# A change to a kernel

A Trainium2 kernel in Tile. Each change is traced through the code before it is run; then its result is given, and at the end why.

## The inputs

From the reference program:

~~~python
D_MODEL = 1024
BATCH = 1
SEQ = 1024
DEPTH = 1
DEC_BATCH = 1
DEC_SEQ = 32
PAST_LEN = 2048
CHUNK = 64
QBLK = 128
PE_DIM = 256
DA_HEADS = 4
DA_HD = 64
DA_VD = 2 * DA_HD
RT_HEADS = 4
RT_KD = 128
RT_VD = 128
D_FF = 2816
CONV_W = 3
N_BUCKETS = 32
MAX_DIST = 128
EPS = 1e-6
ROPE_BASE = 10000.0
DA_Q = DA_HEADS * 2 * DA_HD
DA_K = DA_HEADS * 2 * DA_HD
DA_V = DA_HEADS * DA_VD
RT_Q = RT_HEADS * RT_KD
RT_K = RT_HEADS * RT_KD
RT_V = RT_HEADS * RT_VD
RT_G = RT_HEADS * RT_VD
IN_WIDTHS = (DA_Q, DA_K, DA_V, RT_Q, RT_K, RT_V, RT_G, D_MODEL, D_MODEL)
D_IN = DA_Q + DA_K + DA_V + RT_Q + RT_K + RT_V + RT_G + 2 * D_MODEL
kernel_name = "diffattn_retention_parallel_streaming_encoder"
_first_inputs = setup_inputs
_narrow_inputs = setup_inputs
~~~

The reference program's inputs, by name, type and shape:

~~~text
x_prompt: float32 [1, 1024, 1024]
x_sample: float32 [1, 32, 1024]
p_prompt: float32 [1, 1, 1024, 256]
p_sample: float32 [1, 1, 32, 256]
cache_k: float32 [1, 1, 2048, 4, 128]
cache_v: float32 [1, 1, 2048, 4, 128]
state_ret: float32 [1, 1, 4, 128, 128]
state_conv: float32 [1, 1, 2, 2816]
rel_bias: float32 [32, 4]
g_mix: float32 [1, 1024]
w_in: float32 [1, 1024, 5632]
g_q: float32 [1, 64]
g_k: float32 [1, 64]
lam_q1: float32 [1, 64]
lam_k1: float32 [1, 64]
lam_q2: float32 [1, 64]
lam_k2: float32 [1, 64]
g_da: float32 [1, 128]
g_rt: float32 [1, 128]
w_bd: float32 [1, 512, 1024]
w_br: float32 [1, 512, 1024]
w_o: float32 [1, 1024, 1024]
g_ffn: float32 [1, 1024]
w_g: float32 [1, 1024, 2816]
w_u: float32 [1, 1024, 2816]
conv_w: float32 [1, 3, 2816]
conv_b: float32 [1, 2816]
w_d: float32 [1, 2816, 1024]
g_pe: float32 [1, 1024]
w_pe: float32 [1, 256, 1024]
w_pg: float32 [1, 1024, 1024]
~~~

## The kernel

This version passes the check below. Parts that the changes do not touch are left out, as marked.

~~~python
from contextlib import ExitStack
import numpy as np
import concourse.bass as bass
# ... lines 4 to 10 stand in the diff
AF = mybir.ActivationFunctionType
ALU = mybir.AluOpType
AX = mybir.AxisListType
SEQ, DEC, D, PAST, FF, PED = 1024, 32, 1024, 2048, 2816, 256
T = SEQ + DEC
H = 4
KD = D // 128
NT = SEQ // 128
NF = FF // 128
NKT = PAST // 128
CW = 352
CHUNKS = [(i * CW, CW) for i in range(T // CW)]
EPS = 1e-6
# ... lines 24 to 30 stand in the diff
    c = np.zeros((128, NC_CONST), np.float64)
    i = np.arange(128)
# ... lines 33 to 38 stand in the diff
    scale = 128.0 ** -0.5
    for h in range(H):
# ... lines 41 to 59 left out
    hot = np.zeros((32, 384), np.float32)
# ... lines 61 to 64 left out
def layer_kernel(ctx: ExitStack, tc: tile.TileContext, I, O):
    nc = tc.nc
    V, S, PE, G = nc.vector, nc.scalar, nc.tensor, nc.gpsimd
    def pool(name, bufs=1, stack=ctx, **kw):
        return stack.enter_context(tc.tile_pool(name=name, bufs=bufs, **kw))
    dram = pool("scratch", space=bass.MemoryType.DRAM)
    const = pool("const")
    wp = pool("wp")
    mp = pool("mp")
# ... lines 74 to 78 left out
    d_xT = dram.tile([KD * 128, T], F32, name="d_xT")
    d_od = dram.tile([H * 128, T], F32, name="d_od")
    d_or = dram.tile([H * 128, T], F32, name="d_or")
    d_gt = dram.tile([2 * KD * 128, T], F32, name="d_gt")
    d_b = dram.tile([H, 384], F32, name="d_b")
    def load(out, in_):
        nc.sync.dma_start(out=out, in_=in_)
    def store(out, in_):
        G.dma_start(out=out, in_=in_)
    def gt(n=512):
        return pg.tile([128, 512], F32, name="gt", tag="g")[:, :n]
    def st(n=512):
        return ps_.tile([128, 512], F32, name="st", tag="s")[:, :n]
# ... lines 92 to 102 stand in the diff
        V.tensor_scalar(out=v, in0=ss, scalar1=scale, scalar2=eps, op0=ALU.mult, op1=ALU.add)
        V.tensor_scalar(out=y.bitcast(I32), in0=v.bitcast(I32), scalar1=-0.5, scalar2=MAGIC,
                        op0=ALU.mult, op1=ALU.add)
        for _ in range(3):
            V.scalar_tensor_tensor(out=t, in0=y, scalar=-0.5, in1=y, op0=ALU.mult, op1=ALU.mult)
# ... lines 108 to 140 stand in the diff
            if len(src.shape) == 3:
                k = src.shape[1]
                load(raw.rearrange("p (k c) -> p k c", k=k)[:, :, o:o + w], src)
# ... lines 144 to 159 left out
    def w_unit(w, cols, kt=KD):
        halves = []
        for h0 in range(0, kt, 4):
            pcs, o = [], 0
            for c0, wd in cols:
                pcs.append((o, wd, w[h0 * 128:(h0 + 4) * 128, c0:c0 + wd].rearrange("(k p) c -> p k c", p=128)))
                o += wd
            halves.append(split_w(pcs))
        def get(k):
            return halves[k // 4]((k % 4) * 256, 256)
        return get
# ... lines 171 to 173 left out
    def mm3(ps, ws, xs, first=True, last=True):
# ... lines 175 to 180 left out
    def split_x(hi, lo, src, scale=None):
# ... lines 182 to 188 left out
    def fm(get, j, xs, c0, n, out_pool=None):
        ps = gt(n)
        ks = range(len(xs))
        mm3(ps, [tuple(a[:, j * 128:(j + 1) * 128] for a in get(k)) for k in ks],
            [tuple(a[:, c0:c0 + n] for a in xs[k]) for k in ks])
        return ps
    def act_pair(pl, tag, bufs):
        return tuple(pl.tile([128, T], F32R, name="apair", tag=tag, bufs=bufs) for _ in range(2))
    def bcast_rows(dst, r):
        for b0 in range(0, T, 512):
            n = min(512, T - b0)
            ps = mt()
            for o in range(0, n, 128):
                k = min(128, n - o)
                t = (b0 + o) // 128
# ... lines 204 to 211 stand in the diff
            return p1.tile([128, T], dt, name="ft", tag="F", bufs=6)
        def ztile():
            return p1.tile([128, 8, 128], F32, name="zt", tag="Z", bufs=3)
        def vtile():
            return p1.tile([128, 8, 128], F32, name="vt", tag="V", bufs=3)
        def ptile():
# ... lines 218 to 305 stand in the diff
        V.memset(zero, 0.0)
        V.tensor_copy(qs_h.rearrange("p h q -> p (h q)"), zero[:, 0:256])
        V.tensor_copy(qs_l.rearrange("p h q -> p (h q)"), zero[:, 0:256])
        ks_h = p1.tile([128, H, 32], F32R, name="ks_h")
# ... lines 310 to 317 stand in the diff
                mm3(ps[0:n, :], [tuple(a[:, t * 128:t * 128 + n] for a in A[k]) for k in range(KD)],
# ... lines 319 to 334 stand in the diff
            for i in range(2):
                sq = ztile()
                V.tensor_tensor(out=sq, in0=z[i], in1=z[i], op=ALU.mult)
                V.tensor_reduce(out=ss[:, i * 16:i * 16 + 16], in_=sq.rearrange("p t (m d) -> p (t m) d", m=2),
                                axis=AX.X, op=ALU.add)
# ... lines 340 to 351 left out
            zz = zs.rearrange("p a (m d) -> p (a m) d", m=2)
            V.tensor_tensor(out=zz, in0=zz, in1=r[0:32, 32:36].unsqueeze(2).to_broadcast([32, 4, 64]), op=ALU.mult)
            zz = zs[:, 1, :].rearrange("p (m d) -> p m d", m=2)
# ... lines 355 to 373 stand in the diff
                    for y in (o, x):
                        V.tensor_tensor(out=kl[y:y + 64, cs], in0=ps[o:o + 64, :],
                                        in1=kh[o:o + 64, cs].bitcast(F32), op=ALU.subtract)
# ... lines 377 to 387 left out
        def v_unit(c0, hp, vsmp, outs):
            v2 = [vtile(), vtile()]
            def evac(t, n, ps):
                if t < 8:
                    for i in range(2):
                        S.activation(v2[i][:, t, :], ps[:, i * 128:i * 128 + 128], AF.Copy, scale=rstd[:, t:t + 1])
# ... lines 394 to 420 stand in the diff
                nw = min(n, 256)
                l = small(4, "l", 4)
                pts = []
                for m in range(2):
                    a, kh, kl = akt[h][m]
                    pcs = [(n - w1, w1)] + ([(0, n - w1)] if n > w1 else [])
                    p = ptile()
                    mx = small(4, "mx", 4)
                    tiles = []
# ... lines 430 to 436 stand in the diff
                                           scale=1.0, scalar=-3e38, accum_out=mx[:, 0:1])
# ... lines 438 to 459 left out
                for b in range(0, t + 1, 4):
                    nb = min(4, t + 1 - b)
                    tp = mt()
                    for i in range(nb):
                        PE.transpose(tp[:, i * 128:i * 128 + 128], p[:, (b + i) * 128:(b + i + 1) * 128], ident)
                    pt = mtile()
# ... lines 466 to 473 stand in the diff
                    PE.transpose(ps[:, i * 128:i * 128 + 128], o[:, b * 4 + i, :], ident)
# ... lines 475 to 482 stand in the diff
                h = 2 * hp + hh
                kth = [ftile(F32R), ftile(F32R)]
                ktl = [ftile(F32R), ftile(F32R)]
# ... lines 486 to 509 left out
            S.activation(P2[1], P2[1], AF.Exp, bias=mx[:, 3:4], accum_out=l[:, 1:2])
            V.tensor_tensor(out=l[:, 0:1], in0=l[:, 0:1], in1=l[:, 1:2], op=ALU.add)
            V.reciprocal(out=l[:, 1:2], in_=l[:, 0:1])
# ... lines 513 to 519 stand in the diff
                if b < 4:
                    vr = ptile().rearrange("p (a b) -> p a b", a=4)
                    load(vr, I["cache_v"][0, 0, b * 512:(b + 1) * 512, 2 * hp:2 * hp + 2, :].rearrange(
# ... lines 523 to 530 left out
                if b == 0:
                    acc = [mt(128), mt(128)]
                for i in range(nb):
                    for hh in range(2):
# ... lines 535 to 550 stand in the diff
            get = w_unit(w_in, [(1536 + h * 128, 128), (2048 + h * 128, 128)])
            out = [ftile(), ftile()]
            for j in range(2):
# ... lines 554 to 560 stand in the diff
                    G.tensor_tensor(out=out[j][:, cs], in0=t1[:, :n], in1=t2[:, :n], op=ALU.add)
            qkr[h] = out
        def gr_unit(hp):
            get = w_unit(w_in, [(3072 + hp * 256, 256)])
            for j in range(2):
# ... lines 566 to 572 stand in the diff
                                           op0=ALU.add, op1=ALU.mult)
                sgr[2 * hp + j] = g
        def ret(h):
            q, k = qkr.pop(h)
            v = vts.pop(h)
            g = sgr.pop(h)
            gam = _gamma(h)
            gq = cst[:, C_V + h:C_V + h + 1]
# ... lines 581 to 586 stand in the diff
                ps = st()
# ... lines 588 to 604 left out
            for b in range(2):
# ... lines 606 to 612 left out
                po = mt()
                for i in range(4):
                    c = b * 4 + i
                    PE.matmul(po[:, i * 128:i * 128 + 128], at[:, i * 128:i * 128 + 128], v[:, c, :],
                              start=True, stop=c == 0)
# ... lines 618 to 625 stand in the diff
            ks = mtile()
            S.activation(ks[0:32, 0:128], ps[0:32, 0:128], AF.Copy, scale=cst[0:32, C_V + 8 + h:C_V + 9 + h])
# ... lines 628 to 642 stand in the diff
                    n = 512
                    for i in range(4):
                        PE.transpose(ps[:, i * 128:i * 128 + 128], o[:, b * 4 + i, :], ident)
                else:
                    n = 32
                    PE.transpose(ps[:, 0:32], os_[:, 0, :], ident[0:32, 0:32])
                ot = mtile()
# ... lines 650 to 686 stand in the diff
                       padded_shape=[128, 1060])
# ... lines 688 to 692 left out
    for nm, src in (("d", d_od), ("r", d_or)):
        for h in range(H):
            hi, lo = o_tile(), o_tile()
            raw = late("Y")
# ... lines 697 to 702 stand in the diff
    for u in range(4):
        gd = w_unit(I["w_bd"][0], [(u * 256, 256)], 4)
        gr = w_unit(I["w_br"][0], [(u * 256, 256)], 4)
        for j in range(2):
# ... lines 707 to 709 left out
            load(tr, d_gt[(KD + m) * 128:(KD + m + 1) * 128, :])
            for c0, n in CHUNKS:
# ... lines 712 to 718 stand in the diff
                split_x(mix[m][0][:, cs], mix[m][1][:, cs], t1[:, :n])
    def norm_of(hs):
        pass
# ... lines 722 to 735 stand in the diff
        ss = small(9, "ss9", 1)
        V.memset(ss, 1.0)
# ... lines 738 to 757 left out
    for u in range(4):
        get = w_unit(I["w_o"][0], [(u * 256, 256)])
        for j in range(2):
            m = u * 2 + j
            xT = late("Y")
            load(xT, d_xT[m * 128:(m + 1) * 128, :])
            hm = late("Ho")
            for c0, n in CHUNKS:
                cs = slice(c0, c0 + n)
# ... lines 767 to 773 stand in the diff
        f.append(fp)
    rb1 = rms_rows(facc)
    cout = const.tile([128, 4, NF], F32, name="cout")
    NB = NF // 2
    sd = {}
    def up(b):
        for j in range(2):
# ... lines 781 to 803 left out
            V.tensor_tensor(out=y[:, 1026:1058], in0=y[:, 1026:1058], in1=rb1[:, SEQ:T], op=ALU.mult)
            hi, lo = (ap_.tile([128, T], F32R, name="sA", tag="A", bufs=16) for _ in range(2))
# ... lines 806 to 822 stand in the diff
                ps = gt(n)
                mm3(ps, [wd[j](m * 128, 128) for j in range(2)],
                    [tuple(a[:, c0:c0 + n] for a in xs[j]) for j in range(2)])
                V.tensor_tensor(out=hT[m][:, c0:c0 + n], in0=hT[m][:, c0:c0 + n], in1=ps, op=ALU.add)
            if fin:
                fin(m)
# ... lines 829 to 832 left out
    ps = mt()
# ... lines 834 to 839 left out
    acc2 = [None]
    def fin(m):
# ... lines 842 to 886 stand in the diff
                    t = b * 4 + i
# ... lines 888 to 904 left out
def kernel(**inputs):
# ... lines 906 to 908 left out
    arrays, ins, outs = {}, {}, {}
# ... lines 910 to 913 left out
        ins[name] = nc.dram_tensor(f"in_{name}", a.shape, mybir.dt.from_np(a.dtype), kind="ExternalInput").ap()
    for name, shape in _OUTS:
        outs[name] = nc.dram_tensor(f"out_{name}", shape, F32, kind="ExternalOutput").ap()
# ... lines 917 to 920 left out
~~~

## The check

Each version is built for the chip and then run in the instruction-level simulator with its race detector on. The run must end, and the outputs must be finite and agree with the reference within bounds. A version can fail by a data race, a semaphore race, a deadlock, NaN or inf, wrong values, a read of memory that it has not written, or a refusal by the build. The simulator fills memory that was never written with NaN and refuses most reads of bytes that still belong to an earlier tile. Tile gives a tile its slot at its first write; tiles of one tag take their slots in the order in which the code first writes them, while other ready work may be reordered; a deadlock over slots is found when the kernel is built. The race detector takes semaphore waits and drains, with what follows from them, as order. Queue order serves between TensorE's matmuls and transposes, except in the row-tile case below; on another engine it does not order a compute instruction's write after an earlier compute instruction's read, whatever the distance. It also counts as data races, when nothing orders them, two engines on one PSUM bank and 32-partition quadrant, reads included; two matmuls from different row tiles of one tiling mode into one bank and quadrant; and two Pool instructions in which different Q7 cores both read or both write the same 16 partitions, the cores being counted from each operand's start partition. A wait on an engine's compute instruction covers its earlier compute instructions. Most reads of SBUF or PSUM bytes last written under another tensor's name are refused, padding included.

## Change 1, to the kernel above

~~~diff
--- before.py
+++ after.py
@@ -4,7 +4,6 @@
 import concourse.tile as tile
 from concourse import mybir
 from concourse._compat import with_exitstack
-from concourse.masks import make_identity
 F32 = mybir.dt.float32
 F32R = mybir.dt.float32r
 I32 = mybir.dt.int32
@@ -24,7 +23,8 @@
 LAM0 = 0.2
 MAGIC = 1597463007.0
 C_RM, C_F, C_V, C_MASK, C_J, C_JS = 0, 512, 576, 590, 846, 974
-NC_CONST = C_JS + 64
+C_ID = C_JS + 64
+NC_CONST = C_ID + 128
 def _gamma(h):
     return 1.0 - 2.0 ** (-5.0 - h)
 def _constants():
@@ -33,6 +33,7 @@
     j = np.arange(256)
     c[:, C_MASK:C_MASK + 256] = np.where((i[:, None] < 64) & (j[None, :] >= 192), -1e30, 0.0)
     c[127 - i, C_J + i] = 1.0
+    c[i, C_ID + i] = 1.0
     for m in range(2):
         q = np.arange(32)
         c[127 - q, C_JS + m * 32 + q] = 1.0
@@ -92,11 +93,18 @@
     def mt(n=512):
         return pm.tile([128, 512], F32, name="mt", tag="m")[:, :n]
     def mtile(n=512, dt=F32):
-        return mp.tile([128, n], dt, name="mtile", tag="M", bufs=4)
+        return mp.tile([128, n], dt, name="mtile", tag="M", bufs=3)
+    def etile():
+        return mp.tile([128, CW], F32, name="etile", tag="E", bufs=3)
     def small(n, name="sm", bufs=6):
         return sp.tile([128, n], F32, name=name, tag=f"{name}{n}", bufs=bufs)
     def copy(out, in_):
         S.activation(out, in_, AF.Copy)
+    def after(ins, other):
+        tc.add_manual_dep(ins.ins, other.ins.name,
+                          mybir.DependencyInfo(mybir.DependencyClass.NoSync, mybir.DependencyReason.DATA),
+                          reason="order")
+        return ins
     def rsqrt(y, ss, n, scale, eps=EPS):
         v = small(n, "rsv", 2)
         t = small(n, "rst", 2)
@@ -108,33 +116,40 @@
             V.tensor_tensor(out=t, in0=t, in1=v, op=ALU.mult)
             V.scalar_tensor_tensor(out=y, in0=t, scalar=1.5, in1=y, op0=ALU.add, op1=ALU.mult)
     ident = const.tile([128, 128], F32, name="ident")
-    make_identity(nc, ident)
+    S.dma_start(out=ident, in_=I["c_cst"][:, C_ID:C_ID + 128])
+    gmix_raw = mtile()[0:8, 0:128]
+    S.dma_start(out=gmix_raw, in_=I["g_mix"].rearrange("o (f p) -> (o f) p", p=128))
     ones = const.tile([128, 1], F32, name="ones")
     V.memset(ones, 1.0)
-    vraw = mtile()
-    load(vraw[0:66, 0:128], I["conv_w"].rearrange("o w (f p) -> (o w f) p", p=128))
-    load(vraw[66:110, 0:128], I["state_conv"].rearrange("o b w (f p) -> (o b w f) p", p=128))
-    load(vraw[0:22, 128:256], I["conv_b"].rearrange("o (f p) -> (o f) p", p=128))
-    for n, nm in enumerate(("g_mix", "g_ffn", "g_pe")):
-        load(vraw[22 + 8 * n:30 + 8 * n, 128:256], I[nm].rearrange("o (f p) -> (o f) p", p=128))
-    load(vraw[46:47, 128:256], I["g_da"])
-    load(vraw[47:48, 128:256], I["g_rt"])
-    load(vraw[48:49, 128:192], I["g_q"])
-    load(vraw[48:49, 192:256], I["g_q"])
-    vps = mt()
-    PE.transpose(vps[:, 0:110], vraw[0:110, 0:128], ident[0:110, 0:110])
-    PE.transpose(vps[:, 128:177], vraw[0:49, 128:256], ident[0:49, 0:49])
     convw = const.tile([128, 110], F32, name="convw")
-    V.tensor_copy(convw, vps[:, 0:110])
     cvec = const.tile([128, 49], F32, name="cvec")
-    V.tensor_copy(cvec, vps[:, 128:177])
     convb = cvec[:, 0:22]
-    gmix, gffn, gpe = cvec[:, 22:30], cvec[:, 30:38], cvec[:, 38:46]
+    gffn, gpe = cvec[:, 30:38], cvec[:, 38:46]
+    gmix = const.tile([128, 8], F32, name="gmix")
     gda = const.tile([128, 3], F32, name="gda")
-    V.tensor_scalar(out=gda[:, 0:1], in0=cvec[:, 46:47], scalar1=1.0 - LAM0, scalar2=None, op0=ALU.mult)
-    V.tensor_scalar(out=gda[:, 1:2], in0=cvec[:, 47:48], scalar1=0.5, scalar2=None, op0=ALU.mult)
-    V.tensor_scalar(out=gda[:, 2:3], in0=cvec[:, 48:49], scalar1=0.125, scalar2=None, op0=ALU.mult)
     g_da, g_rt, g_q = gda[:, 0:1], gda[:, 1:2], gda[:, 2:3]
+    gm_ps = mt(8)
+    PE.transpose(gm_ps, gmix_raw, ident[0:8, 0:8])
+    V.tensor_copy(gmix, gm_ps)
+    def vectors():
+        vraw = mtile()
+        S.dma_start(out=vraw[0:66, 0:128], in_=I["conv_w"].rearrange("o w (f p) -> (o w f) p", p=128))
+        S.dma_start(out=vraw[66:110, 0:128], in_=I["state_conv"].rearrange("o b w (f p) -> (o b w f) p", p=128))
+        S.dma_start(out=vraw[0:22, 128:256], in_=I["conv_b"].rearrange("o (f p) -> (o f) p", p=128))
+        for n, nm in enumerate(("g_mix", "g_ffn", "g_pe")):
+            S.dma_start(out=vraw[22 + 8 * n:30 + 8 * n, 128:256], in_=I[nm].rearrange("o (f p) -> (o f) p", p=128))
+        S.dma_start(out=vraw[46:47, 128:256], in_=I["g_da"])
+        S.dma_start(out=vraw[47:48, 128:256], in_=I["g_rt"])
+        S.dma_start(out=vraw[48:49, 128:192], in_=I["g_q"])
+        S.dma_start(out=vraw[48:49, 192:256], in_=I["g_q"])
+        vps = mt()
+        PE.transpose(vps[:, 0:110], vraw[0:110, 0:128], ident[0:110, 0:110])
+        PE.transpose(vps[:, 128:177], vraw[0:49, 128:256], ident[0:49, 0:49])
+        V.tensor_copy(convw, vps[:, 0:110])
+        V.tensor_copy(cvec, vps[:, 128:177])
+        V.tensor_scalar(out=gda[:, 0:1], in0=cvec[:, 46:47], scalar1=1.0 - LAM0, scalar2=None, op0=ALU.mult)
+        V.tensor_scalar(out=gda[:, 1:2], in0=cvec[:, 47:48], scalar1=0.5, scalar2=None, op0=ALU.mult)
+        V.tensor_scalar(out=gda[:, 2:3], in0=cvec[:, 48:49], scalar1=0.125, scalar2=None, op0=ALU.mult)
     def split_w(pieces, resident=False):
         raw = wp.tile([128, 1024], F32, name="wraw", tag="raw", bufs=2)
         for o, w, src in pieces:
@@ -204,8 +219,19 @@
                 PE.matmul(ps[:, o:o + k], r[0:k, t:t + 1].to_broadcast([k, 128]), ident[0:k, 0:k],
                           start=True, stop=True)
             V.tensor_copy(dst[:, b0:b0 + n], ps[:, :n])
+    rstd_b = const.tile([128, T], F32, name="rstd_b")
     w_in = I["w_in"][0]
     A = [act_pair(ap_, "A", 16) for _ in range(KD)]
+    def gate_unit(u):
+        get = w_unit(w_in, [(3584 + u * 256, 256)])
+        for j in range(2):
+            for c0, n in CHUNKS:
+                ps = fm(get, j, A, c0, n)
+                z = etile()
+                V.tensor_tensor(out=z[:, :n], in0=ps, in1=rstd_b[:, c0:c0 + n], op=ALU.mult)
+                S.activation(z[:, :n], z[:, :n], AF.Tanh, scale=0.5)
+                r0 = (u * 2 + j) * 128
+                store(d_gt[r0:r0 + 128, c0:c0 + n], z[:, :n])
     with ExitStack() as p1s:
         p1 = pool("p1", stack=p1s)
         def ftile(dt=F32):
@@ -218,88 +244,103 @@
             return p1.tile([128, 1024], F32, name="pt", tag="P", bufs=3)
         def otile():
             return p1.tile([128, 8, 128], F32, name="ot", tag="O", bufs=1)
-        cst = p1.tile([128, C_MASK], F32, name="cst")
-        load(cst, I["c_cst"][:, 0:C_MASK])
         ssx = const.tile([128, 9], F32, name="ssx")
         V.memset(ssx, 1.0)
         rstd = const.tile([128, 9], F32, name="rstd")
-        groups = [[0, 1], [2, 3], [4, 5], [6, 7], [8]]
-        for gi, grp in enumerate(groups):
-            xts = []
+        def tok(t):
+            return 128 if t < 8 else 32
+        def qk_weights(h):
+            return w_unit(w_in, [(h * 128, 128), (512 + h * 128, 128)])
+        xts = []
+        for t in range(9):
+            xt = vtile().rearrange("p a b -> p (a b)") if 3 <= t < 6 else ptile()
+            load(xt[0:tok(t), :], I["x_prompt"][0, t * 128:(t + 1) * 128, :] if t < 8 else I["x_sample"][0])
+            xts.append(xt)
+            if t == 1:
+                qk0 = qk_weights(0)
+        for gi, grp in enumerate([[0], [1], [2, 3], [4, 5], [6, 7], [8]]):
             for t in grp:
-                n = 128 if t < 8 else 32
-                xt = ptile()
-                src = I["x_prompt"][0, t * 128:(t + 1) * 128, :] if t < 8 else I["x_sample"][0]
-                load(xt[0:n, :], src)
-                junk = ztile().rearrange("p a b -> p (a b)")
-                S.activation(junk[0:n, :], xt[0:n, :], AF.Square, accum_out=ssx[0:n, t:t + 1])
-                xts.append((xt, n))
-            w = sum(n for _, n in xts)
+                n = tok(t)
+                junk = otile().rearrange("p a b -> p (a b)")
+                S.activation(junk[0:n, :], xts[t][0:n, :], AF.Square, accum_out=ssx[0:n, t:t + 1])
+            w = sum(tok(t) for t in grp)
             c0 = grp[0] * 128
-            for k in range(KD):
-                ps = st(w)
-                for i, (xt, n) in enumerate(xts):
-                    PE.transpose(ps[:, i * 128:i * 128 + n], xt[0:n, k * 128:(k + 1) * 128], ident[0:n, 0:n])
-                xT = mtile()[:, :w]
-                copy(xT, ps)
-                store(d_xT[k * 128:(k + 1) * 128, c0:c0 + w], xT)
-                hi, lo = A[k][0][:, c0:c0 + w], A[k][1][:, c0:c0 + w]
-                V.tensor_scalar(out=hi, in0=ps, scalar1=gmix[:, k:k + 1], scalar2=None, op0=ALU.mult)
-                V.scalar_tensor_tensor(out=lo, in0=ps, scalar=gmix[:, k:k + 1], in1=hi.bitcast(F32),
-                                       op0=ALU.mult, op1=ALU.subtract)
-            if gi == 1:
+            for k0 in range(0, KD, 4):
+                stg = ftile()
+                xs = stg[:, 0:4 * w].rearrange("p (k c) -> p k c", k=4)
+                for k1 in range(0, 4, 2):
+                    ps = st(2 * w)
+                    for kk in range(2):
+                        k = k0 + k1 + kk
+                        for i, t in enumerate(grp):
+                            n = tok(t)
+                            PE.transpose(ps[:, kk * w + i * 128:kk * w + i * 128 + n],
+                                         xts[t][0:n, k * 128:(k + 1) * 128], ident[0:n, 0:n])
+                    copy(stg[:, k1 * w:(k1 + 2) * w], ps)
+                    for kk in range(2):
+                        k = k0 + k1 + kk
+                        x1 = stg[:, (k1 + kk) * w:(k1 + kk + 1) * w]
+                        hi, lo = A[k][0][:, c0:c0 + w], A[k][1][:, c0:c0 + w]
+                        V.tensor_scalar(out=hi, in0=x1, scalar1=gmix[:, k:k + 1], scalar2=None, op0=ALU.mult)
+                        V.scalar_tensor_tensor(out=lo, in0=x1, scalar=gmix[:, k:k + 1], in1=hi.bitcast(F32),
+                                               op0=ALU.mult, op1=ALU.subtract)
+                store(d_xT[k0 * 128:(k0 + 4) * 128, c0:c0 + w].rearrange("(k p) c -> p k c", p=128), xs)
+            if gi == 2:
                 rsqrt(rstd[:, 0:4], ssx[:, 0:4], 4, 1.0 / D)
-            if gi == 4:
+            if gi == 5:
                 rsqrt(rstd[:, 4:9], ssx[:, 4:9], 5, 1.0 / D)
-        rstd_b = p1.tile([128, T], F32, name="rstd_b")
-        bcast_rows(rstd_b, rstd)
+        cst = p1.tile([128, C_MASK], F32, name="cst")
         cosr = p1.tile([128, T], F32, name="cosr")
         sinr = p1.tile([128, T], F32, name="sinr")
-        for i in range(2):
-            load(cosr[64 * i:64 * i + 64, :], I["c_rot"][0:64, :])
-            load(sinr[64 * i:64 * i + 64, :], I["c_rot"][64:128, :])
-        V.tensor_tensor(out=cosr, in0=cosr, in1=rstd_b, op=ALU.mult)
-        V.tensor_tensor(out=sinr[0:64, :], in0=sinr[0:64, :], in1=rstd_b[0:64, :], op=ALU.mult)
-        V.scalar_tensor_tensor(out=sinr[64:128, :], in0=sinr[64:128, :], scalar=-1.0, in1=rstd_b[64:128, :],
-                               op0=ALU.mult, op1=ALU.mult)
+        def rotary_tables():
+            load(cst, I["c_cst"][:, 0:C_MASK])
+            for i in range(2):
+                load(cosr[64 * i:64 * i + 64, :], I["c_rot"][0:64, :])
+                load(sinr[64 * i:64 * i + 64, :], I["c_rot"][64:128, :])
+            bcast_rows(rstd_b, rstd)
+            V.tensor_tensor(out=cosr, in0=cosr, in1=rstd_b, op=ALU.mult)
+            V.tensor_tensor(out=sinr[0:64, :], in0=sinr[0:64, :], in1=rstd_b[0:64, :], op=ALU.mult)
+            V.scalar_tensor_tensor(out=sinr[64:128, :], in0=sinr[64:128, :], scalar=-1.0, in1=rstd_b[64:128, :],
+                                   op0=ALU.mult, op1=ALU.mult)
+            V.scalar_tensor_tensor(out=sgn, in0=cst[:, C_V + 13:C_V + 14], scalar=nlam,
+                                   in1=cst[:, C_V + 12:C_V + 13], op0=ALU.mult, op1=ALU.add)
         gk = p1.tile([128, 64], F32, name="gk")
-        load(gk, I["g_k"].to_broadcast([128, 64]))
-        lamv = mtile()[:, 0:256].rearrange("p (a b) -> p a b", a=4)
-        for i, nm in enumerate(("lam_q1", "lam_k1", "lam_q2", "lam_k2")):
-            load(lamv[:, i, :], I[nm].to_broadcast([128, 64]))
-        lamp = mtile()[:, 0:128].rearrange("p (a b) -> p a b", a=2)
-        V.tensor_tensor(out=lamp, in0=lamv[:, 0:4:2, :], in1=lamv[:, 1:4:2, :], op=ALU.mult)
+        S.dma_start(out=gk, in_=I["g_k"].to_broadcast([128, 64]))
         lam2 = p1.tile([128, 2], F32, name="lam2")
-        V.tensor_reduce(out=lam2, in_=lamp, axis=AX.X, op=ALU.add)
-        S.activation(lam2, lam2, AF.Exp)
         nlam = p1.tile([128, 1], F32, name="nlam")
-        V.tensor_tensor(out=nlam, in0=lam2[:, 1:2], in1=lam2[:, 0:1], op=ALU.subtract)
-        V.tensor_scalar(out=nlam, in0=nlam, scalar1=-LAM0, scalar2=None, op0=ALU.add)
         sgn = p1.tile([128, 1], F32, name="sgn")
-        V.scalar_tensor_tensor(out=sgn, in0=cst[:, C_V + 13:C_V + 14], scalar=nlam,
-                               in1=cst[:, C_V + 12:C_V + 13], op0=ALU.mult, op1=ALU.add)
         rb = p1.tile([32, 4], F32, name="rb")
-        load(rb, I["rel_bias"])
-        hot = mtile()
-        load(hot[0:32, 0:384], I["c_hot"])
-        bps = mt()
-        PE.matmul(bps[0:4, 0:384], rb, hot[0:32, 0:384], start=True, stop=True)
-        bsb = mtile()
-        V.tensor_copy(bsb[0:4, 0:384], bps[0:4, 0:384])
-        load(d_b, bsb[0:4, 0:384])
         bias = p1.tile([128, H, 256], F32, name="bias")
         bias_s = p1.tile([128, 2, 160], F32, name="bias_s")
-        bc = mtile()
-        load(bc[:, 0:NC_CONST - C_MASK], I["c_cst"][:, C_MASK:NC_CONST])
-        for h in range(H):
-            hank = mtile()
-            load(hank[:, 0:256], bass.AP(tensor=d_b.tensor, offset=d_b.offset + 384 * h, ap=[[1, 128], [1, 256]]))
-            bp = mt()
-            PE.matmul(bp[:, 0:256], bc[:, C_J - C_MASK:C_J - C_MASK + 128], hank[:, 0:256], start=True, stop=True)
-            V.tensor_tensor(out=bias[:, h, :], in0=bp[:, 0:256], in1=bc[:, 0:256], op=ALU.add)
-            PE.matmul(bp[0:64, 256:416], bc[:, C_JS - C_MASK:C_JS - C_MASK + 64], hank[:, 0:160], start=True, stop=True)
-            o = 64 * (h % 2)
-            V.tensor_copy(bias_s[o:o + 64, h // 2, :], bp[0:64, 256:416])
+        def small_tables():
+            lamv = mtile()[:, 0:256].rearrange("p (a b) -> p a b", a=4)
+            for i, nm in enumerate(("lam_q1", "lam_k1", "lam_q2", "lam_k2")):
+                load(lamv[:, i, :], I[nm].to_broadcast([128, 64]))
+            lamp = mtile()[:, 0:128].rearrange("p (a b) -> p a b", a=2)
+            V.tensor_tensor(out=lamp, in0=lamv[:, 0:4:2, :], in1=lamv[:, 1:4:2, :], op=ALU.mult)
+            V.tensor_reduce(out=lam2, in_=lamp, axis=AX.X, op=ALU.add)
+            S.activation(lam2, lam2, AF.Exp)
+            V.tensor_tensor(out=nlam, in0=lam2[:, 1:2], in1=lam2[:, 0:1], op=ALU.subtract)
+            V.tensor_scalar(out=nlam, in0=nlam, scalar1=-LAM0, scalar2=None, op0=ALU.add)
+            load(rb, I["rel_bias"])
+            hot = mtile()
+            load(hot[0:32, 0:384], I["c_hot"])
+            bps = mt()
+            PE.matmul(bps[0:4, 0:384], rb, hot[0:32, 0:384], start=True, stop=True)
+            bsb = mtile()
+            V.tensor_copy(bsb[0:4, 0:384], bps[0:4, 0:384])
+            load(d_b, bsb[0:4, 0:384])
+            bc = mtile()
+            load(bc[:, 0:C_ID - C_MASK], I["c_cst"][:, C_MASK:C_ID])
+            for h in range(H):
+                hank = mtile()
+                load(hank[:, 0:256], bass.AP(tensor=d_b.tensor, offset=d_b.offset + 384 * h, ap=[[1, 128], [1, 256]]))
+                bp = mt()
+                PE.matmul(bp[:, 0:256], bc[:, C_J - C_MASK:C_J - C_MASK + 128], hank[:, 0:256], start=True, stop=True)
+                V.tensor_tensor(out=bias[:, h, :], in0=bp[:, 0:256], in1=bc[:, 0:256], op=ALU.add)
+                PE.matmul(bp[0:64, 256:416], bc[:, C_JS - C_MASK:C_JS - C_MASK + 64], hank[:, 0:160], start=True, stop=True)
+                o = 64 * (h % 2)
+                V.tensor_copy(bias_s[o:o + 64, h // 2, :], bp[0:64, 256:416])
         qs_h = p1.tile([128, H, 64], F32R, name="qs_h")
         qs_l = p1.tile([128, H, 64], F32R, name="qs_l")
         zero = mtile()
@@ -310,8 +351,7 @@
         ks_l = p1.tile([128, H, 32], F32R, name="ks_l")
         vs = p1.tile([32, H, 128], F32, name="vs")
         vrs = p1.tile([32, H, 128], F32, name="vrs")
-        def tok_unit(cols, evac):
-            get = w_unit(w_in, cols)
+        def tok_unit(get, evac):
             for t in range(9):
                 n = 128 if t < 8 else 32
                 ps = gt(256)
@@ -319,16 +359,18 @@
                     [get(k) for k in range(KD)])
                 evac(t, n, ps)
         akt = {}
+        zqk = {}
+        last_s = []
         def qk_unit(h):
             z = [ztile(), ztile()]
-            zs = p1.tile([32, 2, 128], F32, name="zs", tag="zs", bufs=2)
+            zs = p1.tile([32, 2, 128], F32, name="zs", tag="zs", bufs=1)
             def evac(t, n, ps):
                 if t < 8:
                     for i in range(2):
                         S.activation(z[i][:, t, :], ps[:, i * 128:i * 128 + 128], AF.Copy, scale=rstd[:, t:t + 1])
                 else:
                     S.activation(zs, ps[0:32, :].rearrange("p (a b) -> p a b", a=2), AF.Copy, scale=rstd[0:32, 8:9])
-            tok_unit([(h * 128, 128), (512 + h * 128, 128)], evac)
+            tok_unit(qk0 if h == 0 else qk_weights(h), evac)
             ss = small(36, "ssq", 2)
             V.memset(ss, 1.0)
             r = small(36, "rq", 2)
@@ -355,19 +397,26 @@
             V.tensor_tensor(out=zz, in0=zz, in1=gk[0:32, :].unsqueeze(1).to_broadcast([32, 2, 64]), op=ALU.mult)
             store(O["k_prompt"][0, 0, :, h, :].rearrange("(t p) d -> p t d", p=128), z[1])
             store(O["k_sample"][0, 0, :, h, :], zs[:, 1, :])
+            zqk[h] = (z, zs)
+        def qk_prep(h):
+            z, zs = zqk.pop(h)
             a1, a2, kh1, kh2, kl1, kl2 = (ftile(F32R) for _ in range(6))
             for b in range(2):
                 cs = slice(b * 512, b * 512 + 512)
                 ps = st()
                 for i in range(4):
-                    PE.transpose(ps[:, i * 128:i * 128 + 128], z[0][:, b * 4 + i, :], ident)
+                    ins = PE.transpose(ps[:, i * 128:i * 128 + 128], z[0][:, b * 4 + i, :], ident)
+                    if last_s:
+                        after(ins, last_s[-1])
                 for a, o, x in ((a1, 0, 64), (a2, 64, 0)):
                     S.activation(a[o:o + 64, cs], ps[o:o + 64, :], AF.Copy, scale=g_q[o:o + 64])
                     V.scalar_tensor_tensor(out=a[x:x + 64, cs], in0=ps[o:o + 64, :], scalar=g_q[o:o + 64],
                                            in1=a[o:o + 64, cs].bitcast(F32), op0=ALU.mult, op1=ALU.subtract)
                 ps = st()
                 for i in range(4):
-                    PE.transpose(ps[:, i * 128:i * 128 + 128], z[1][:, b * 4 + i, :], ident)
+                    ins = PE.transpose(ps[:, i * 128:i * 128 + 128], z[1][:, b * 4 + i, :], ident)
+                    if last_s:
+                        after(ins, last_s[-1])
                 for kh, kl, o, x in ((kh1, kl1, 0, 64), (kh2, kl2, 64, 0)):
                     copy(kh[o:o + 64, cs], ps[o:o + 64, :])
                     copy(kh[x:x + 64, cs], ps[o:o + 64, :])
@@ -394,27 +443,29 @@
                 else:
                     S.activation(vsmp[:, 2 * hp:2 * hp + 2, :], ps[0:32, :].rearrange("p (a b) -> p a b", a=2),
                                  AF.Copy, scale=rstd[0:32, 8:9])
-            tok_unit([(c0 + hp * 256, 256)], evac)
+            tok_unit(w_unit(w_in, [(c0 + hp * 256, 256)]), evac)
             for i in range(2):
                 vts[2 * hp + i] = v2[i]
                 if outs:
                     store(O["v_prompt"][0, 0, :, 2 * hp + i, :].rearrange("(t p) d -> p t d", p=128), v2[i])
             if outs:
                 store(O["v_sample"][0, 0, :, 2 * hp:2 * hp + 2, :], vsmp[:, 2 * hp:2 * hp + 2, :])
-        def head_norm(o3, n):
+        def out_ss(n):
+            ss = small(n, "ssn", 2)
+            V.memset(ss, 1.0)
+            return ss
+        def out_evac(dst, src, ss, scale=1.0):
+            S.activation(dst, src, AF.Square, scale=scale, accum_out=ss)
+            S.activation(dst, src, AF.Copy, scale=scale)
+        def head_norm(o3, ss, n):
             np_ = o3.shape[0]
-            sq = ztile()
-            V.tensor_tensor(out=sq[0:np_, 0:n, :], in0=o3, in1=o3, op=ALU.mult)
-            ss = small(n, "ssn", 2)
             r = small(n, "rn", 2)
-            if np_ < 128:
-                V.memset(ss, 1.0)
-            V.tensor_reduce(out=ss[0:np_, :], in_=sq[0:np_, 0:n, :], axis=AX.X, op=ALU.add)
             rsqrt(r, ss, n, 1.0 / 128)
             V.tensor_tensor(out=o3, in0=o3, in1=r[0:np_, :].unsqueeze(2).to_broadcast([np_, n, 128]), op=ALU.mult)
         def att(h):
             v = vts.pop(h)
             o = otile()
+            oss = out_ss(8)
             for t in range(NT):
                 n = (t + 1) * 128
                 w1 = min(n, 512)
@@ -430,7 +481,8 @@
                     for c0, w in pcs:
                         ps = st(w)
                         PE.matmul(ps, a[:, t * 128:t * 128 + 128], kh[:, c0:c0 + w], start=True, stop=False)
-                        PE.matmul(ps, a[:, t * 128:t * 128 + 128], kl[:, c0:c0 + w], start=False, stop=True)
+                        last_s.append(PE.matmul(ps, a[:, t * 128:t * 128 + 128], kl[:, c0:c0 + w],
+                                                start=False, stop=True))
                         tiles.append(ps)
                     near = tiles[0][:, w1 - nw:w1]
                     V.tensor_tensor_reduce(out=near, in0=near, in1=bias[:, h, 256 - nw:256], op0=ALU.add, op1=ALU.max,
@@ -466,8 +518,8 @@
                     copy(pt[:, 0:nb * 128], tp[:, 0:nb * 128])
                     for i in range(nb):
                         PE.matmul(po, pt[:, i * 128:i * 128 + 128], v[:, b + i, :], start=b + i == 0, stop=b + i == t)
-                S.activation(o[:, t, :], po, AF.Copy, scale=r[:, 0:1])
-            head_norm(o, 8)
+                out_evac(o[:, t, :], po, oss[:, t:t + 1], r[:, 0:1])
+            head_norm(o, oss, 8)
             for b in range(2):
                 ps = mt()
                 for i in range(4):
@@ -475,8 +527,6 @@
                 ot = mtile()
                 S.activation(ot, ps, AF.Copy, scale=g_da)
                 store(d_od[h * 128:(h + 1) * 128, b * 512:b * 512 + 512], ot)
-        o_sb = otile()
-        o_s = o_sb[0:32, 0:H, :]
         def att_sample(hp):
             P2 = [ftile(), ftile()]
             for hh in range(2):
@@ -513,7 +563,6 @@
             V.tensor_tensor(out=l[:, 1:2], in0=l[:, 1:2], in1=sgn, op=ALU.mult)
             fold = mtile()
             V.tensor_scalar(out=fold[:, 0:64], in0=cst[:, C_F:C_F + 64], scalar1=l[:, 1:2], scalar2=None, op0=ALU.mult)
-            po = mt(256)
             for b in range(5):
                 nb = 4 if b < 4 else 1
                 nk = 128 if b < 4 else 32
@@ -535,16 +584,18 @@
                         rhs = vr[:, i, hh * 128:hh * 128 + 128] if b < 4 else vs[:, 2 * hp + hh, :]
                         PE.matmul(acc[hh][0:32, :], pt[0:nk, i * 64 + hh * 32:i * 64 + hh * 32 + 32], rhs,
                                   start=b == 0 and i == 0, stop=b == 4)
+            o_s = otile()[0:32, 0:2, :]
+            oss = out_ss(2)
             for hh in range(2):
-                copy(o_s[:, 2 * hp + hh, :], acc[hh][0:32, :])
-        def att_sample_end():
-            head_norm(o_s, 4)
+                out_evac(o_s[:, hh, :], acc[hh][0:32, :], oss[0:32, hh:hh + 1])
+            head_norm(o_s, oss, 2)
             ps = mt()
-            for h in range(H):
-                PE.transpose(ps[:, h * 32:h * 32 + 32], o_s[:, h, :], ident[0:32, 0:32])
+            for hh in range(2):
+                PE.transpose(ps[:, hh * 32:hh * 32 + 32], o_s[:, hh, :], ident[0:32, 0:32])
             ot = mtile()
-            S.activation(ot[:, 0:128], ps[:, 0:128], AF.Copy, scale=g_da)
-            store(d_od[:, SEQ:T].rearrange("(h p) q -> p h q", p=128), ot[:, 0:128].rearrange("p (h q) -> p h q", h=4))
+            S.activation(ot[:, 0:64], ps[:, 0:64], AF.Copy, scale=g_da)
+            store(d_od[256 * hp:256 * hp + 256, SEQ:T].rearrange("(h p) q -> p h q", p=128),
+                  ot[:, 0:64].rearrange("p (h q) -> p h q", h=2))
         qkr = {}
         sgr = {}
         def qkr_unit(h):
@@ -554,7 +605,7 @@
                 for c0, n in CHUNKS:
                     ps = fm(get, j, A, c0, n)
                     cs = slice(c0, c0 + n)
-                    t1, t2 = mtile(), mtile()
+                    t1, t2 = etile(), etile()
                     V.tensor_tensor(out=t1[:, :n], in0=ps, in1=cosr[:, cs], op=ALU.mult)
                     V.tensor_tensor(out=t2[0:64, :n], in0=ps[64:128, :], in1=sinr[64:128, cs], op=ALU.mult)
                     V.tensor_tensor(out=t2[64:128, :n], in0=ps[0:64, :], in1=sinr[0:64, cs], op=ALU.mult)
@@ -566,7 +617,7 @@
                 g = ftile()
                 for c0, n in CHUNKS:
                     ps = fm(get, j, A, c0, n)
-                    z, t = mtile(), mtile()
+                    z, t = etile(), etile()
                     V.tensor_tensor(out=z[:, :n], in0=ps, in1=rstd_b[:, c0:c0 + n], op=ALU.mult)
                     S.activation(t[:, :n], z[:, :n], AF.Tanh, scale=0.5)
                     V.scalar_tensor_tensor(out=g[:, c0:c0 + n], in0=t[:, :n], scalar=1.0, in1=z[:, :n],
@@ -581,6 +632,7 @@
             kt = ztile()
             sall = ztile()
             o = otile()
+            oss = out_ss(9)
             os_ = p1.tile([32, 1, 128], F32, name="os_", tag="os_", bufs=1)
             rm = cst[:, C_RM + h * 128:C_RM + h * 128 + 128]
             for b in range(2):
@@ -618,8 +670,9 @@
                     if c:
                         PE.matmul(po[:, i * 128:i * 128 + 128], q[:, c * 128:c * 128 + 128], sall[:, c - 1, :],
                                   start=False, stop=True)
-                S.activation(o[:, b * 4:b * 4 + 4, :].rearrange("p a b -> p (a b)"), po, AF.Copy, scale=gq)
-            s0 = small(128, "s0", 2)
+                for i in range(4):
+                    out_evac(o[:, b * 4 + i, :], po[:, i * 128:i * 128 + 128], oss[:, b * 4 + i:b * 4 + i + 1], gq)
+            s0 = small(128, "s0", 1)
             load(s0, I["state_ret"][0, 0, h])
             ps = st()
             PE.transpose(ps[0:32, 0:128], k[:, SEQ:T], ident)
@@ -628,15 +681,17 @@
             PE.matmul(ps[0:32, 128:160], k[:, SEQ:T], q[:, SEQ:T], start=True, stop=True)
             V.tensor_tensor(out=ks[0:32, 128:160], in0=ps[0:32, 128:160], in1=rm[0:32, 0:32], op=ALU.mult)
             PE.matmul(ps[:, 256:384], ks[0:32, 0:128], vrs[:, h, :], start=True, stop=True)
-            sn = small(128, "sn", 2)
+            sn = small(128, "sn", 1)
             V.scalar_tensor_tensor(out=sn, in0=s0, scalar=float(gam ** 32), in1=ps[:, 256:384], op0=ALU.mult, op1=ALU.add)
             store(O["ret_sample"][0, 0, h], sn)
             po = mt(128)
             PE.matmul(po[0:32, :], ks[0:32, 128:160], vrs[:, h, :], start=True, stop=False)
             PE.matmul(po[0:32, :], q[:, SEQ:T], s0, start=False, stop=True)
-            S.activation(os_[:, 0, :], po[0:32, :], AF.Copy, scale=gq[0:32])
-            head_norm(o, 8)
-            head_norm(os_, 1)
+            out_evac(os_[:, 0, :], po[0:32, :], oss[0:32, 8:9], gq[0:32])
+            orr = small(9, "rn", 2)
+            rsqrt(orr, oss, 9, 1.0 / 128)
+            V.tensor_tensor(out=o, in0=o, in1=orr[:, 0:8].unsqueeze(2).to_broadcast([128, 8, 128]), op=ALU.mult)
+            V.tensor_scalar(out=os_[:, 0, :], in0=os_[:, 0, :], scalar1=orr[0:32, 8:9], scalar2=None, op0=ALU.mult)
             for b in range(3):
                 ps = mt()
                 if b < 2:
@@ -650,37 +705,43 @@
                 V.scalar_tensor_tensor(out=ot[:, :n], in0=ps[:, :n], scalar=g_rt, in1=g[:, b * 512:b * 512 + n],
                                        op0=ALU.mult, op1=ALU.mult)
                 store(d_or[h * 128:(h + 1) * 128, b * 512:b * 512 + n], ot[:, :n])
-        def gate_unit(u):
-            get = w_unit(w_in, [(3584 + u * 256, 256)])
-            for j in range(2):
-                for c0, n in CHUNKS:
-                    ps = fm(get, j, A, c0, n)
-                    z = mtile()
-                    V.tensor_tensor(out=z[:, :n], in0=ps, in1=rstd_b[:, c0:c0 + n], op=ALU.mult)
-                    S.activation(z[:, :n], z[:, :n], AF.Tanh, scale=0.5)
-                    r0 = (u * 2 + j) * 128
-                    store(d_gt[r0:r0 + 128, c0:c0 + n], z[:, :n])
+        vectors()
         qk_unit(0)
+        qk_prep(0)
+        small_tables()
         v_unit(1024, 0, vs, True)
+        rotary_tables()
         att(0)
         qk_unit(1)
+        qk_prep(1)
+        gate_unit(0)
         att(1)
         qk_unit(2)
+        qk_prep(2)
         v_unit(1024, 1, vs, True)
         att(2)
         qk_unit(3)
+        qk_prep(3)
+        gate_unit(1)
         att(3)
-        for hp in range(2):
-            v_unit(2560, hp, vrs, False)
-            gr_unit(hp)
-            for h in (2 * hp, 2 * hp + 1):
-                qkr_unit(h)
-                ret(h)
+        gate_unit(2)
+        v_unit(2560, 0, vrs, False)
+        gr_unit(0)
+        qkr_unit(0)
+        ret(0)
+        qkr_unit(1)
+        ret(1)
+        v_unit(2560, 1, vrs, False)
+        gr_unit(1)
+        qkr_unit(2)
+        ret(2)
         att_sample(0)
+        gate_unit(3)
+        qkr_unit(3)
+        ret(3)
         att_sample(1)
-        att_sample_end()
-        for u in range(8):
-            gate_unit(u)
+        gate_unit(4)
+        gate_unit(5)
     lp = pool("late")
     def late(tag, dt=F32, n=T):
         return lp.tile([128, n], dt, name="lt" + tag, tag=tag, bufs={"Fo": 9, "Ho": 8, "Y": 4}[tag],
@@ -697,6 +758,8 @@
             load(raw, src[h * 128:(h + 1) * 128, :])
             split_x(hi, lo, raw)
             outs[nm, h] = (hi, lo)
+    for u in range(6, 8):
+        gate_unit(u)
     xd = [outs["d", h] for h in range(H)]
     xr = [outs["r", h] for h in range(H)]
     mix = [tuple(ap_.tile([128, T], F32R, name="mix", tag="A", bufs=16) for _ in range(2)) for _ in range(KD)]
@@ -712,7 +775,7 @@
                 cs = slice(c0, c0 + n)
                 pd = fm(gd, j, xd, c0, n)
                 pr = fm(gr, j, xr, c0, n)
-                t1, t2 = mtile(), mtile()
+                t1, t2 = etile(), etile()
                 V.scalar_tensor_tensor(out=t1[:, :n], in0=td[:, cs], scalar=1.0, in1=pd, op0=ALU.add, op1=ALU.mult)
                 V.scalar_tensor_tensor(out=t2[:, :n], in0=tr[:, cs], scalar=1.0, in1=pr, op0=ALU.add, op1=ALU.mult)
                 V.tensor_tensor(out=t1[:, :n], in0=t1[:, :n], in1=t2[:, :n], op=ALU.add)
@@ -722,14 +785,14 @@
     hT = []
     facc = None
     f = []
-    def sq_add(acc, src):
+    def sq_add(acc, src, m):
         if acc is None:
             acc = late("Y")
             S.activation(acc, src, AF.Square)
             return acc
         sq = late("Y")
         S.activation(sq, src, AF.Square)
-        V.tensor_tensor(out=acc, in0=acc, in1=sq, op=ALU.add)
+        (V if m >= KD - 2 else G).tensor_tensor(out=acc, in0=acc, in1=sq, op=ALU.add)
         return acc
     def rms_rows(acc):
         ps = mt(16)
@@ -767,7 +830,7 @@
                 ps = fm(get, j, mix, c0, n)
                 V.scalar_tensor_tensor(out=hm[:, cs], in0=ps, scalar=0.5, in1=xT[:, cs], op0=ALU.mult, op1=ALU.add)
             hT.append(hm)
-            facc = sq_add(facc, hm)
+            facc = sq_add(facc, hm, m)
     for m in range(KD):
         fp = f_tiles(m)
         split_x(fp[0], fp[1], hT[m], gffn[:, m:m + 1])
@@ -806,17 +869,16 @@
             for c0, n in CHUNKS:
                 ps = fm(gu, 0, f, c0, n)
                 e = min(c0 + n, SEQ)
-                s = mtile()
+                s = etile()
                 V.tensor_tensor(out=s[:, 0:e - c0], in0=ps[:, 0:e - c0], in1=y[:, c0:e], op=ALU.mult)
                 if c0 + n > SEQ:
                     V.tensor_tensor(out=s[:, SEQ - c0:n], in0=ps[:, SEQ - c0:n], in1=y[:, 1026:1058], op=ALU.mult)
                 split_x(hi[:, c0:c0 + n], lo[:, c0:c0 + n], s[:, :n])
             sd[ft] = (hi, lo)
-    def down(b, fin=None):
-        wd = []
-        for j in range(2):
-            r0 = (2 * b + j) * 128
-            wd.append(split_w([(0, 1024, I["w_d"][0, r0:r0 + 128, :])]))
+    def down_weights(b):
+        return [split_w([(0, 1024, I["w_d"][0, r0:r0 + 128, :])]) for r0 in (2 * b * 128, 2 * b * 128 + 128)]
+    def down(b, fin=None, wd=None):
+        wd = wd or down_weights(b)
         xs = [sd.pop(2 * b), sd.pop(2 * b + 1)]
         for m in range(KD):
             for c0, n in CHUNKS:
@@ -842,45 +904,43 @@
         fp = f_tiles(m)
         split_x(fp[0], fp[1], hT[m], gpe[:, m:m + 1])
         f2.append(fp)
-        acc2[0] = sq_add(acc2[0], hT[m])
-    down(NB - 1, fin)
+        acc2[0] = sq_add(acc2[0], hT[m], m)
     pT = [tuple(ap_.tile([128, T], F32R, name="pT", tag="A", bufs=16) for _ in range(2)) for _ in range(2)]
+    wd_last = down_weights(NB - 1)
     for b in range(3):
-        tl = []
-        nt = 4 if b < 2 else 1
-        for i in range(nt):
-            t = b * 4 + i
-            n = 128 if t < 8 else 32
-            pr = mtile()
-            load(pr[0:n, 0:256], I["p_prompt"][0, 0, t * 128:(t + 1) * 128, :] if t < 8 else I["p_sample"][0, 0])
-            tl.append((pr, n))
+        w = 512 if b < 2 else 32
+        pr = late("Y")[:, 0:1024].rearrange("p (a c) -> p a c", a=4)
+        if b < 2:
+            load(pr, I["p_prompt"][0, 0, b * 512:(b + 1) * 512, :].rearrange("(a p) c -> p a c", p=128))
+        else:
+            load(pr[0:32, 0, :], I["p_sample"][0, 0])
         for k in range(2):
             ps = st()
-            w = 0
-            for pr, n in tl:
-                PE.transpose(ps[:, w:w + n], pr[0:n, k * 128:(k + 1) * 128], ident[0:n, 0:n])
-                w += n
+            for i in range(0, w, 128):
+                n = min(128, w)
+                PE.transpose(ps[:, i:i + n], pr[0:n, i // 128, k * 128:(k + 1) * 128], ident[0:n, 0:n])
             split_x(pT[k][0][:, b * 512:b * 512 + w], pT[k][1][:, b * 512:b * 512 + w], ps[:, :w])
+    wpe = [split_w([(0, 1024, I["w_pe"][0, k * 128:(k + 1) * 128, :])], True) for k in range(2)]
+    down(NB - 1, fin, wd_last)
     rb2 = rms_rows(acc2[0])
-    wpe = [split_w([(0, 1024, I["w_pe"][0, k * 128:(k + 1) * 128, :])], True) for k in range(2)]
     for u in range(4):
         get = w_unit(I["w_pg"][0], [(u * 256, 256)])
         for j in range(2):
             m = u * 2 + j
             for c0, n in CHUNKS:
                 cs = slice(c0, c0 + n)
-                pp = gt(n)
+                pp = st(n)
                 mm3(pp, [wpe[k](m * 128, 128) for k in range(2)],
                     [tuple(a[:, cs] for a in pT[k]) for k in range(2)])
                 pq = fm(get, j, f2, c0, n)
-                z = mtile()
+                z = etile()
                 V.tensor_tensor(out=z[:, :n], in0=pq, in1=rb2[:, cs], op=ALU.mult)
                 S.activation(z[:, :n], z[:, :n], AF.Tanh, scale=0.5)
                 V.scalar_tensor_tensor(out=z[:, :n], in0=z[:, :n], scalar=1.0, in1=pp, op0=ALU.add, op1=ALU.mult)
                 V.scalar_tensor_tensor(out=hT[m][:, cs], in0=z[:, :n], scalar=0.5, in1=hT[m][:, cs],
                                        op0=ALU.mult, op1=ALU.add)
             for b in range(3):
-                ps = st()
+                ps = mt()
                 nt = 4 if b < 2 else 1
                 yt = mtile()
                 for i in range(nt):
~~~

### Trace

**Step 1. Hunks in order.**
- The identity moves from `make_identity` to 128 new columns of `c_cst`.
- Tag "M" goes from 4 to 3 buffers. A new tag "E" has 3 buffers of 352 floats. `after` adds NoSync edges.
- `ident` and `g_mix` are loaded on the ScalarE queue. The other vectors move into `vectors()`.
- `rstd_b` moves to `const`, and `gate_unit` moves ahead of `p1`.
- The x phase loads nine tiles up front, in tags P and V. It stages through "F" and uses "O" as junk.
- The tables become functions.
- `qk_unit` splits into unit and prep. `zs` has 1 buffer.
- `out_evac` and `out_ss` replace the squares in `head_norm`.
- `att_sample` finishes each head pair by itself.
- The schedule interleaves gates, retention and samples. Gates 6 and 7 run after `p1` closes.
- `sq_add` uses Pool for early m. `pT`, `wd_last` and `wpe` come earlier. `pp` uses tag "s" and the last transposes use "m".

**Step 2. Identity and vectors.** `C_ID` = 974+64 = 1038 and `NC_CONST` = 1166. `c[i, C_ID + i] = 1.0` writes the diagonal of columns 1038..1165, and the load takes exactly those. `bc` now loads 1038-590 = 448 columns into a 512-wide tile. `gmix_raw` is [8,128], its transpose writes `gm_ps` [128,8], and `gmix` is copied before the x loop reads it. `vraw` rows 0..109 of the first half and 0..48 of the second are all written before their transposes. `vectors()` is called before `qk_prep(0)` reads `g_q`. No byte here is read unwritten.

**Step 3. x tiles.** Can the early loads lock each other? P receives t = 0,1,2,6,7,8 and V receives 3,4,5, with 3 slots each. Load 6 waits for tile 0 to be released. Tile 0 is read by Square and the transposes, which need `ident`, "O", "s" and "F", and none of these needs load 6. `qk0` is issued at t=1, ahead of the blocked load. Its raw tiles are consumed by splits that do not wait for x. The chain advances.

**Step 4. Staging indices.** Group [0] has w=128: `st(256)`, and `stg` columns 0..511. Group [2,3] has w=256: `st(512)`, offsets kk*256+i*128 end at 512, and `stg` ends at 1024 of 1056. Group [8] has w=32: `ps` 64 columns, `stg` 128, A columns 1024..1055. Only ScalarE reads the bank, while VectorE reads SBUF. The DRAM store covers rows k0*128 to (k0+4)*128, matching the four slices. `ssx` was set to 1.0 before the partial rows of t=8, so `rsqrt` sees finite input.

**Step 5. Tables.** `rotary_tables` comes after `small_tables`, so `nlam` exists when `sgn` is made. `cst` is loaded inside it, before `ret` or `att_sample`. `rstd_b` is filled there before `gate_unit(0)`. In `small_tables`, tag M holds `bc` plus rotating `hank`: two live, three slots.

**Step 6. Norms.** `out_evac` does Square with the accumulator, then Copy over the same destination. Both read the PSUM source and are on one engine, and Tile orders the overwrite. Square(scale*x) is the square of the value that Copy writes. For `ret`, columns 0..7 get full rows, and column 8 gets rows 0:32 over a memset. `orr[0:32, 8:9]` matches `os_`. For the sample, `oss[0:32, hh:hh+1]` feeds `head_norm(o_s, oss, 2)`, with shapes [32,2,128] and r [128,2]. The per-pair store covers 256 rows of `d_od`, and two pairs cover all 512. The values agree.

**Step 7. `after`.** `last_s` is empty for `qk_prep(0)`. For `qk_prep(1)` it holds the final score matmul of `att(0)`, which is earlier in code and also on TensorE. Queue order serves there, and the edge points backwards, so it makes no cycle if `ins` is the later end. Data edges are still tracked.

**Step 8. Tags Z, V, O.** `qk_unit` holds two Z plus `sq`, which is three. `ret` holds `kt` and `sall`. `zs` is popped by its prep before the next unit. V holds two value tiles per pair, plus the x tiles long released. O has one slot and sequential users.

**Step 9. Tag F under the new order.** Is there room in six slots? `qk_prep` takes six, freed by `att`. `gr_unit(1)` writes `sgr[2]` and `sgr[3]`, `qkr_unit(2)` adds two, and `ret(2)` frees three. `sgr[3]` then stays live through `att_sample(0)`, because `ret(3)` is later. `att_sample` declares two `P2`, and per hh two `kth` and two `ktl`. For hh=1 the count is 1 + 2 + 4 = 7 if all four key tiles must live together. If the half [0] is scored before half [1] is first written, the peak is 1 + 2 + 2 = 5. Slots are given at first write, so the declaration alone does not decide it. The lines between the declarations and the Exp (486 to 509) are left out, so this remains open. It is the one real deadlock candidate.

**Step 10. Tag A late.** Gates 6 and 7 read `A` after `outs` is built. `mix` takes 16 A tiles while `outs` is live, so `outs` cannot be in the 16-slot tag A, and the gates do not block it. `mix` comes after the gates in code. At the end `pT` takes 4, and the last `sd` pairs take 4. The placement of `f_tiles` is left out. Sixteen tiles over 9 "Fo" slots would leave 7 in A.

**Step 11. Tag Y and weights.** Three `pr` tiles come first, then `acc2` and `sq`, against four slots. `pr` is [128,4,256] from 1024 columns. The third block writes and reads only rows 0:32 of slice 0. `wd_last` is non-empty, so `wd or` keeps it, and `wpe` is resident.

**Step 12. PSUM and engines.** `pp` in "s" and `pq` in "g" are different tiles, and the final transposes use "m". Bank totals do not change. Pool's `sq_add` touches only SBUF fp32.

**Step 13. Space.** In the p1 phase `rstd_b` only moves. M and E together add 2176 bytes, while `zs`, `s0` and `sn` give back 2048. Small tags add little. In the late phase about 6.4 KiB is added, less about 1 KiB from `s0` and `sn`. Late tags sum to 21*4240 = 89040 bytes before padding, against roughly 91,500 bytes now in p1. The full total cannot be formed.

**Step 14. Weighing.** No race, wrong value or unwritten read was found. The riskiest new access is `att_sample(0)` taking F slots while `sgr[3]` is held. It would surface as a build deadlock if all four key tiles must live together. The printed lines do not show that they must. `S.activation(P2[1], P2[1], ...)` over the full 1056 columns shows `P2[i]` paired with `kth[i]`, which allows processing half by half. The forecast is a pass, with deadlock as the main alternative.

Verdict before the run: it passes the check (chance of passing: 60 in 100).

### Result

The version passed the check.

## Why change 1 passed

A near version read memory that it had not written, or went out of bounds:

~~~text
RuntimeError: Attempt to read data for sbuf tensor gk_437 (id: 76) accessed memory that's uninitialized
~~~

From that version to this one (the hunks that bear on the fault; 13 others are left out):

~~~diff
--- before.py
+++ after.py
@@ -298,4 +306,5 @@
                                    in1=cst[:, C_V + 12:C_V + 13], op0=ALU.mult, op1=ALU.add)
         gk = p1.tile([128, 64], F32, name="gk")
+        S.dma_start(out=gk, in_=I["g_k"].to_broadcast([128, 64]))
         lam2 = p1.tile([128, 2], F32, name="lam2")
         nlam = p1.tile([128, 1], F32, name="nlam")
@@ -305,5 +314,4 @@
         bias_s = p1.tile([128, 2, 160], F32, name="bias_s")
         def small_tables():
-            load(gk, I["g_k"].to_broadcast([128, 64]))
             lamv = mtile()[:, 0:256].rearrange("p (a b) -> p a b", a=4)
             for i, nm in enumerate(("lam_q1", "lam_k1", "lam_q2", "lam_k2")):
~~~

The easiest break is turning straight-line setup into functions called later. A tile must be written before the code's first read of it, because Tile derives dependencies from the traced accesses.

`gk` is read inside `qk_unit`, in `in1=gk[0:32, :].unsqueeze(1).to_broadcast([32, 2, 64])`. The schedule calls `qk_unit(0)` and `qk_prep(0)` before `small_tables()`. This version keeps `S.dma_start(out=gk, in_=I["g_k"].to_broadcast([128, 64]))` directly after the allocation, outside any function, so all 128 rows and 64 columns are written first.

The near version had `load(gk, ...)` inside `small_tables`. Its message names `gk_437` as uninitialized. The reader is likely one of the `gk` multiplies of `qk_unit(0)`; the message does not name the instruction. The refusal of unwritten bytes is the check's rule, and the order comes from the code.

The other deferred writers also precede their readers. `vectors()` fills `gda` before `qk_prep(0)` reads `g_q`. `small_tables()` makes `nlam`, `bias` and `bias_s` before `rotary_tables()` uses `nlam` and `att(0)` uses `bias`. `rotary_tables()` fills `rstd_b` before `gate_unit(0)`.

On a chip. No chip run of this version is shown, and a pass in the simulator leaves that open.

The trace in hindsight. The forecast was right, but the real risk was missed. No step mentions `gk`. Step 5 checked `nlam`, `cst` and `rstd_b`, and step 2 checked `vectors()`, so the method was right but incomplete. Step 14's "No race, wrong value or unwritten read was found" rests on that gap, and its riskiest access was a slot question instead.

Step 14 is false where `S.activation(P2[1], P2[1], ...)` "shows `P2[i]` paired with `kth[i]`": that line names `P2[1]`, `mx` and `l`, and no `kth`.

Steps 9 and 10 rested partly on left-out lines, and step 13 formed no full total. Step 13's "about 6.4 KiB" is a slip of units: the 4224 bytes of `rstd_b` and the 2176 of M and E make 6400 bytes, which is 6.25 KiB. The pass settles that the F slots around `att_sample(0)` do not deadlock, that the late A tiles fit and that the space suffices.

To carry over. When setup code is moved into functions that are called later, list every tile they write and find its first reader in the call schedule. Each write, such as the load of `gk`, must be traced before that reader.
